# A change to a kernel

A Trainium2 kernel in raw Bass. Each change is traced through the code before it is run; then its result is given, and at the end why.

## The inputs

From the reference program:

~~~python
D_MODEL = 1024
BATCH = 1
SEQ = 256
DEPTH = 1
N_META = 16
CONV_WIDTH = 3
D_CONV = D_MODEL
CONV_GROUPS = 16
SB_HEAD_DIM = 64
SB_HEADS = 16
D_ATTN = SB_HEADS * SB_HEAD_DIM
N_BRANCH = 2
D_IN = 3 * D_CONV + 3 * D_ATTN + N_BRANCH * D_MODEL
D_FF = 2816
Q_BLOCK = 128
RMS_EPS = 1e-6
DEPTH_2 = 2
SSD_WIDTH = D_MODEL
SSD_HEAD_DIM = 64
SSD_HEADS = SSD_WIDTH // SSD_HEAD_DIM
SSD_GROUPS = 2
SSD_HEADS_PER_GROUP = SSD_HEADS // SSD_GROUPS
SSD_STATE = 64
SSD_CONV = 4
SSD_CHUNK = 128
SSD_CONV_DIM = SSD_WIDTH + 2 * SSD_GROUPS * SSD_STATE
GLA_HEADS = 8
GLA_VALUE_WIDTH = D_MODEL
GLA_KEY_WIDTH = D_MODEL // 2
GLA_HEAD_K = GLA_KEY_WIDTH // GLA_HEADS
GLA_HEAD_V = GLA_VALUE_WIDTH // GLA_HEADS
GLA_GATE_RANK = 16
GLA_GATE_NORMALIZER = 16.0
GLA_CHUNK = 64
EVEN_SPLITS = (SSD_WIDTH, SSD_CONV_DIM, SSD_HEADS, GLA_KEY_WIDTH, GLA_KEY_WIDTH, GLA_VALUE_WIDTH, GLA_GATE_RANK, GLA_VALUE_WIDTH)
EVEN_IN_WIDTH = sum(EVEN_SPLITS)
MOBA_HEADS = 16
MOBA_HEAD_DIM = 64
def setup_inputs(seed=0):
    out = dict(first_inputs(seed))
    for name, value in second_inputs(seed + 1).items():
        if name != "x":
            out[name + "_2"] = value
    return out
def setup_inputs(seed=0):
    import zlib
    import numpy as np
    out = dict(_drawn_inputs(seed))
    spreads = {}
    factors = {'b_gate': 7.532,
     'even_norm_2': 3.858,
     'even_conv_b_2': 6.131,
     'even_ssd_norm_2': 7.505,
     'even_gate_b_2': 5.795,
     'even_gla_norm_2': 8.0,
     'odd_norm_2': 8.0,
     'final_norm_2': 20.306,
     'even_d_skip_2': 22.345}
    for name, (base, spread) in spreads.items():
        noise = np.random.default_rng([zlib.crc32(name.encode()), seed]).standard_normal(out[name].shape)
        drawn = base * np.exp(spread * noise) if base else spread * noise
        out[name] = jnp.asarray(drawn.astype(out[name].dtype))
    for name, factor in factors.items():
        out[name] = (out[name] * factor).astype(out[name].dtype)
    return out
~~~

## The kernel

This version passes the check below. Parts that the changes do not touch are left out, as marked.

~~~python
from contextlib import ExitStack
import numpy as np
import concourse.bass as bass
from concourse import mybir
F32 = mybir.dt.float32
F32R = mybir.dt.float32r
I32 = mybir.dt.int32
ALU = mybir.AluOpType
ACT = mybir.ActivationFunctionType
AX_X = mybir.AxisListType.X
P = 128
D = 1024
KT = D // P
META = 16
L = 256
T = META + L
# ... lines 17 to 27 left out
CC = 256 + 128
# ... lines 29 to 88 left out
BPC = 8
CW = BPC * P
# ... lines 91 to 97 left out
NBLOCKS, NOUTS = _b, _o
NCHUNKS = NBLOCKS // BPC
assert NCHUNKS * BPC == NBLOCKS
# ... lines 101 to 104 left out
for _name, _n in (("g_pre_mix", 8), ("g_post_mix", 8), ("g_pre_ffn", 8), ("g_post_ffn", 8), ("even_norm", 8),
# ... lines 106 to 110 left out
RAW = 4
RING = 4
# ... lines 113 to 120 left out
def build(nc, xT, params, weights, masks, gate_w2, out, scratch):
    with ExitStack() as ctx:
# ... lines 123 to 125 left out
        def S(name):
            if name not in sems:
                sems[name] = ctx.enter_context(nc.semaphore(name))
            return sems[name]
        raw = sb("raw_weights", RAW * CW)
        whi = sb("weights_hi", RING * CW, F32R)
        wlo = sb("weights_lo", RING * CW, F32R)
        xhi_t = sb("x_hi", KT * T, F32R)
# ... lines 134 to 150 left out
        xhi, xlo, H = v3(xhi_t[:], KT), v3(xlo_t[:], KT), v3(h_t[:], KT)
# ... lines 152 to 255 left out
        mo = A9(2, L)
        fin = arena[:, 0:2 * KT * P].rearrange("p (c a b) -> p c a b", c=2, a=KT)
        SSB = 7
        def bank(n):
            return ps[:, n, :]
        def low_bank(i):
            return bank((4, 6)[i // 2])[:, L * (i % 2):L * (i % 2) + L]
        block = ctx.enter_context(nc.Block())
        class Steps:
            def __init__(self, eng, own):
                self.eng, self.own, self.n, self.last = eng, own, {}, None
            def sig(self, ins, name, k=1):
                ins.then_inc(S(name), k)
                self.n[name] = self.n.get(name, 0) + k
                self.last = (name, self.n[name])
                return ins
            def step(self, ins):
                return self.sig(ins, self.own)
            def settle(self):
                if self.last:
                    self.eng.wait_ge(S(self.last[0]), self.last[1])
        def need(eng, name, n):
            if n > 0:
                eng.wait_ge(S(name), n)
        freed = {}
        parts = 0
        for s_, i_, b_, n_ in STREAM:
            f = FIRST_BLOCK[s_, i_]
            for j in range(len(b_)):
                if (f + j) % BPC == BPC - 1:
                    if j == len(b_) - 1:
                        freed[(f + j) // BPC] = ("out_ready", FIRST_OUT[s_, i_] + n_)
                    elif n_ > 1:
                        parts += 1
                        freed[(f + j) // BPC] = ("chunk_read", parts)
                    else:
                        parts += 1
                        freed[(f + j) // BPC] = ("chunk_read", parts)
        def chunk_of(tile):
            f = FIRST_BLOCK[tile]
            return [c for c in range(f // BPC, (f + BLOCKS_OF[tile]) // BPC + 1)
                    if f <= c * BPC + BPC - 1 < f + BLOCKS_OF[tile]]
        taken = {}
        cnt = {}
        for s_, i_, b_, n_ in STREAM:
            name = {"v": "v_scaled", "gc": "gate_raw", "ga": "gate_raw", "pc": "conv_merged", "pa": "att_merged", "wo": "mout_ready",
                    "fd": "mout_ready", "fu": "u_ready", "fg": "ffn_y", "es": "small_ready", "ez": "z_half",
                    "eg": "z_half", "ev": "v_taken", "eb": "conv_in",
                    "ec": "conv_in", "ex": "conv_in", "eo1": "eo1_taken", "eo2": "h_ready", "mo": "h_ready", "mz": "mz_half"}.get(s_, "out_taken")
            for o in range(n_):
                if name == "h_ready" and s_ == "eo2" and i_ == 0:
                    cnt[name] = 2 * KT
                cnt[name] = cnt.get(name, 0) + 1
                taken[FIRST_OUT[s_, i_] + o] = (name, cnt[name])
        HALF = {t: n for n, t in enumerate((s_, i_) for s_, i_, b_, n_ in STREAM if s_ in ("eb", "ec", "ex", "ez", "eg"))}
        CONVS = [t for t in HALF if t[0] in ("eb", "ec", "ex")]
        K_TAKEN = [taken[FIRST_OUT["ek", p]][1] for p in range(4)]
        STORES = ((0, 0, 2), (0, 2, 5), (0, 5, KT), (1, 0, 4), (1, 4, KT))
        @block.sync
        def _(sp_):
            half = CW // 2
# ... lines 317 to 328 stand in the diff
                    sp_.dma_start(msk[:, EARLY_MASKS:MASK_COLS], masks[:, EARLY_MASKS:MASK_COLS]).then_inc(
                        S("load_late_masks"), 16)
                if c >= RAW:
                    sp_.wait_ge(S("lo_ready"), c - RAW + 1)
                s = c % RAW
                sp_.dma_start(raw[:, s * CW:(s + 1) * CW], weights[c]).then_inc(S(f"raw{s}"), 16)
            for n in (0, 2, 4):
                c, i0, i1 = STORES[n]
                sp_.wait_ge(S("final"), n + 1)
                sp_.dma_start(out[c, :, i0:i1, :], fin[:, c, i0:i1, :]).then_inc(S("stored"), 16)
            sp_.wait_ge(S("stored"), 16 * len(STORES))
        @block.gpsimd
        def _(pool):
            g = Steps(pool, "pool_step")
            g.sig(nc.gpsimd.memset(aw[:, 0, 0:L], 1.0), "zeroed")
            g.sig(nc.gpsimd.memset(keysT[:, :, T:3 * P], 0.0), "zeroed")
            g.sig(nc.gpsimd.memset(vals[:, 2, :], 0.0), "zeroed")
            g.sig(nc.gpsimd.memset(vturn[:, :, T:3 * P], 0.0), "zeroed")
            def add_squares(base, t0, count=KT - 1):
                for i in range(1, count):
                    pool.wait_ge(S("sq_ready"), base + i + 1)
                    g.settle()
                    ins = nc.gpsimd.tensor_tensor(sq[:, 0, t0:T], sq[:, 0, t0:T], sq[:, i, t0:T], ALU.add)
                    g.sig(ins, "sq_summed") if i == count - 1 else g.step(ins)
            add_squares(KT, TA)
            def ffn_scale(i):
                pool.wait_ge(S("gelu_ready"), i + 1)
                g.settle()
                g.sig(nc.gpsimd.tensor_tensor(fgl[:, i % 2, :], fgl[:, i % 2, :], rinv[:, META:T], ALU.mult),
                      "gelu_scaled")
            def ffn_low(i):
                pool.wait_ge(S("ffn_hi"), i + 1)
                g.settle()
                g.sig(nc.gpsimd.tensor_tensor(flo[:, i, :], fy[:, i % 2, :], fhi[:, i, :].bitcast(F32),
                                              ALU.subtract), "ffn_split")
            ffn_scale(0)
            ffn_scale(1)
            ffn_low(0)
            ffn_low(1)
            for i in range(2, FT):
                ffn_scale(i)
                if i > 2:
                    ffn_low(i - 1)
            ffn_low(FT - 1)
            for buf in (cT, scr2[:, :, 0:3], scans[:], qe, qg, sc):
                g.sig(nc.gpsimd.memset(buf, 0.0), "zeroed")
            add_squares(3 * KT, META)
            def ssd_weights(u):
                for h in (2 * u, 2 * u + 1):
                    pool.wait_ge(S("decay_exp"), h + 1)
                    g.settle()
                    g.sig(nc.gpsimd.tensor_tensor(dec[:, h % 4, :], dec[:, h % 4, :], cb[:, h // 8, :], ALU.mult),
                          "m_ready")
            def ssd_add(u):
                pool.wait_ge(S("sqy_ready"), u + 1)
                g.settle()
                g.sig(nc.gpsimd.tensor_tensor(sqacc, sqacc, sqy[:, u % 2, :], ALU.add), "sum_part")
            def gla_keys(p):
                k = p % 2
                pool.wait_ge(S("gla_exp"), p + 1)
                pool.wait_ge(S("out_taken"), K_TAKEN[p])
# ... lines 390 to 392 left out
            def gla_products(p):
# ... lines 394 to 397 left out
                for e in range(2):
                    rows = slice(64 * e, 64 * e + 64)
# ... lines 400 to 415 left out
            for p in range(4):
                if p:
                    ssd_weights(2 * p)
                else:
                    gla_args(0)
                if p:
                    gla_keys(p)
                else:
                    pool.wait_ge(S("gla_exp"), 1)
                gla_products(p)
                if p:
                    ssd_add(2 * p - 1)
                    ssd_weights(2 * p + 1)
                if p:
                    ssd_add(2 * p)
                if p < 3:
                    gla_args(p + 1)
            ssd_add(KT - 1)
            add_squares(5 * KT, META)
            add_squares(6 * KT, META)
        @block.scalar
        def _(act):
            a = Steps(act, "act_step")
            A = nc.scalar.activation
            def exp_and_ln():
                nc.scalar.preload_act_table_set("natural_log_exp_and_others")
            act.dma_start(prm[:], params).then_inc(S("load_params"), 16)
            exp_and_ln()
            nxt = [0]
            def split_hi():
                c = nxt[0]
                nxt[0] += 1
                if c >= NCHUNKS:
                    return
                act.wait_ge(S(f"raw{c % RAW}"), 16 * (c // RAW + 1))
                if c >= RING:
                    act.wait_ge(S(freed[c - RING][0]), freed[c - RING][1])
                    act.wait_ge(S("lo_ready"), c - RING + 1)
                s = c % RING
                a.sig(A(whi[:, s * CW:(s + 1) * CW], raw[:, (c % RAW) * CW:(c % RAW + 1) * CW], ACT.Copy), "hi_ready")
            def feed(tile):
                for _ in chunk_of(tile):
                    split_hi()
            def x_high_of(kt, gain, t0, base):
                act.wait_ge(S("h_ready"), base + kt + 1)
                a.sig(A(xhi[:, kt, t0:T], H[:, kt, t0:T], ACT.Copy, scale=pcol(gain, kt)), "x_hi")
                a.sig(A(sq[:, kt, t0:T], H[:, kt, t0:T], ACT.Square), "sq_ready")
            def x_high(gain, t0, base):
                for kt in range(KT):
                    x_high_of(kt, gain, t0, base)
            def inverse_rms(dst, width, total, nth, src=None, cols=None):
                act.wait_ge(S("sums_ready"), nth)
                src = bank(SSB)[:, 0:width] if src is None else src
                a.step(A(dst, src, ACT.Ln, scale=1.0 / total, bias=epsb))
                a.settle()
                a.sig(A(dst, dst, ACT.Exp, scale=-0.5), "rms_ready")
            epsb = mask("eps")
            one = mask("one")
            act.wait_ge(S("load_params"), 16)
            half = CW // 2
            def first_high(kt):
# ... lines 477 to 493 stand in the diff
            act.dma_start(gw2[:], gate_w2).then_inc(S("load_gate"), 16)
            for n in range(2):
                a.sig(A(sq[:, 4 * n:4 * n + 4, 0:T], H[:, 4 * n:4 * n + 4, 0:T], ACT.Square), "sq_ready", 4)
            feed(("k", 0))
            feed(("k", 1))
            act.wait_ge(S("load_masks"), 16)
            inverse_rms(rinv[:, 0:T], T, D, 1)
            for i in range(2, KT):
                feed(("k", i))
            def take_values_of(i):
                act.wait_ge(S("v_T"), i + 1)
                a.sig(A(vals[:, :, P * i:P * i + P], bank(4 + i % 2)[:, 0:3 * P].rearrange("p (t c) -> p t c", t=3),
                        ACT.Copy), "v_turned")
            for i in range(KT):
                feed(("v", i))
                if i:
                    take_values_of(i - 1)
            act.wait_ge(S("load_late_masks"), 16)
            a.sig(A(later, mask("neg_ones"), ACT.Copy), "neg_masks")
            a.sig(A(at_or_later, mask("neg_tri"), ACT.Copy), "neg_masks")
            def fail_high(p):
                for e in range(2):
                    act.wait_ge(S("f_ready"), 2 * p + e + 1)
                    a.sig(A(f_hi[:, e, :], fz[:, e, :], ACT.Copy), "f_hi")
            def softplus_part(p):
                act.wait_ge(S("z_ready"), p + 1)
                need(act, "f_ready", 2 * p)
                for e in range(2):
                    a.step(A(sp[:, e, :], bank(4 + e)[:, 0:ZC], ACT.Abs))
                for e in range(2):
                    act.wait_ge(S("act_step"), a.n["act_step"] - 1)
                    a.step(A(sp[:, e, :], sp[:, e, :], ACT.Exp, scale=-1.0))
                for e in range(2):
                    act.wait_ge(S("act_step"), a.n["act_step"] - 1 + e)
                    a.sig(A(sp[:, e, :], sp[:, e, :], ACT.Ln, bias=one), "sp_ready")
            def weights_of(p):
                need(act, "av_ready", p)
                for e in range(2):
                    act.wait_ge(S("loga_taken"), 2 * p + e + 1)
                    a.sig(A(aw[:, e, :], fz[:, e, :], ACT.Exp), "a_ready")
            def att_high(p):
                act.wait_ge(S("av_ready"), p + 1)
                a.sig(A(yhi[:, ATT, p, :], bank(6 + p % 2)[:, 0:NA], ACT.Copy), "att_hi")
            for p in range(KT):
                feed(("q", p))
                if p:
                    weights_of(p - 1)
                else:
                    take_values_of(KT - 1)
                feed(("c", p))
                softplus_part(p)
                feed(("h", p))
                fail_high(p)
                if p:
                    att_high(p - 1)
                feed(("b", p))
                act.wait_ge(S("conv_y"), p + 1)
                a.sig(A(yhi[:, CONV, p, :], bb[:, p % 2, :], ACT.Copy), "conv_hi")
            feed(("gc", 0))
            weights_of(KT - 1)
            for i in range(0, KT, 2):
# ... lines 555 to 564 left out
                for j in (i, i + 1):
                    feed(("pa", j))
                    act.wait_ge(S("merged_y"), j + 1)
                    a.sig(A(yhi[:, MERGED, j, :], mm1[:, j % 2, :], ACT.Copy), "merged_hi")
# ... lines 569 to 590 left out
            def ffn_tap(i):
                act.wait_ge(S("u_ready"), i + 1)
                a.sig(A(fcv[:, i % 2, :], fu[:, i % 2, 0:L], ACT.Copy, scale=pcol("conv_ffn", i)), "tap_ready")
# ... lines 594 to 597 left out
            def ffn_high(i):
                act.wait_ge(S("ffn_y"), i + 1)
                a.sig(A(fhi[:, i, :], fy[:, i % 2, :], ACT.Copy), "ffn_hi")
# ... lines 601 to 677 left out
            a.step(A(rcol[:, 0:1], bank(6)[:, 0:1], ACT.Copy))
            a.step(A(rcol[:, 1:2], bank(6)[:, P:P + 1], ACT.Copy))
            a.sig(A(tkc, bank(6)[:, 256:512].rearrange("p (a b) -> p a b", a=2), ACT.Copy), "tkc_ready")
# ... lines 681 to 683 left out
            def decays(u):
                act.wait_ge(S("spread"), 16 * (u + 1))
                need(act, "y_ready", u - 1)
                for h in (2 * u, 2 * u + 1):
                    for t in range(2):
                        w_ = slice(0, L) if t == 0 else slice(L, CC)
                        a.step(A(dec[:, h % 4, w_], bc[:, h % 2, P * t:L], ACT.Relu,
# ... lines 691 to 697 left out
            def take_values(p):
                need(act, "gla_o", p - 1)
                for o in range(2):
                    n = FIRST_OUT["ev", p] + o
                    act.wait_ge(S("out_ready"), n + 1)
                    a.sig(A(vb[:, p % 2, o, :], bank(BANK_OF[n])[:, 0:L], ACT.Copy, scale=rcol[:, o:o + 1]), "v_taken")
            def take_keys(p):
                act.wait_ge(S("klT_ready"), p + 1)
                need(act, "kv_ready", p - 1)
                a.sig(A(klt[:, p % 2].rearrange("p a b -> p (a b)"), bank(6)[:, 0:L], ACT.Copy), "klt_ready")
            def ssd_high(u):
                act.wait_ge(S("yz_ready"), u + 1)
                need(act, "sum_part", u - 2)
                a.sig(A(ehi[:, u, :], xs[:, u, :], ACT.Copy, scale=pcol("ssd_norm", u)), "ye_hi")
# ... lines 712 to 734 left out
            def gla_high(p):
                for h in (2 * p, 2 * p + 1):
                    act.wait_ge(S("gla_og"), h + 1)
                    a.sig(A(ehi[:, KT + h, :], gs[:, h % 4, :], ACT.Copy), "go_hi")
# ... lines 739 to 818 left out
            def prob_copy(j):
                act.wait_ge(S("p_T"), j + 1)
                need(act, "m_av", j)
                for e in range(2):
                    a.sig(A(prT[:, e, :], bank(4 + 2 * (j % 2) + e)[:, 0:CC], ACT.Copy), "p_taken")
            def m_high(j):
                act.wait_ge(S("mo_ready"), j + 1)
                a.sig(A(ehi[:, j, :], mo[:, j % 2, :], ACT.Copy), "mo_hi")
# ... lines 827 to 836 left out
                    j = i - MZ_LAG
                    feed(("mz", j))
                    act.wait_ge(S("mz_half"), j + 1)
                    a.sig(A(mzs[:, j % 4, :], mz[:, j % 2, :], ACT.Tanh), "mz_tanh")
            prob_copy(KT - 1)
            m_high(KT - 1)
            exp_and_ln()
            for i in range(KT - 1):
                feed(("mo", i))
                act.wait_ge(S("h_ready"), 3 * KT + i + 1)
                a.sig(A(sq[:, i, META:T], H[:, i, META:T], ACT.Square), "sq_ready")
                a.sig(A(fin[:, :, i, :], H[:, i, META:T].rearrange("p (c t) -> p c t", c=2), ACT.Copy,
                        scale=pcol("final_norm", i)), "gained")
            feed(("mo", KT - 1))
            for c in range(2):
                w_ = slice(META + P * c, META + P * c + P)
                act.wait_ge(S("h_ready"), 3 * KT + KT + c)
                a.sig(A(sq[:, KT - 1, w_], H[:, KT - 1, w_], ACT.Square), "sq_ready")
            for c in range(2):
                w_ = slice(META + P * c, META + P * c + P)
                a.sig(A(fin[:, c, KT - 1, :], H[:, KT - 1, w_], ACT.Copy, scale=pcol("final_norm", KT - 1)), "gained")
                inverse_rms(rinv[:, w_], P, D, 8 + c, bank((SSB, 6)[c])[:, 0:P])
            for n in (1, 3):
                c, i0, i1 = STORES[n]
                act.wait_ge(S("final"), n + 1)
                act.dma_start(out[c, :, i0:i1, :], fin[:, c, i0:i1, :]).then_inc(S("stored"), 16)
            act.wait_ge(S("stored"), 16 * len(STORES))
        @block.vector
        def _(dve):
            d = Steps(dve, "dve_step")
            V = nc.vector
            nxt = [0]
            TT, STT, TS = V.tensor_tensor, V.scalar_tensor_tensor, V.tensor_scalar
            def split_lo():
                c = nxt[0]
                nxt[0] += 1
                if c >= NCHUNKS:
                    return
                dve.wait_ge(S("hi_ready"), c + 1)
                s = c % RING
                d.sig(TT(wlo[:, s * CW:(s + 1) * CW], raw[:, (c % RAW) * CW:(c % RAW + 1) * CW],
                         whi[:, s * CW:(s + 1) * CW].bitcast(F32), ALU.subtract), "lo_ready")
            def feed(tile):
                for _ in chunk_of(tile):
                    split_lo()
            def result(tile, o=0, width=NA):
                n = FIRST_OUT[tile] + o
                dve.wait_ge(S("out_ready"), n + 1)
                return bank(BANK_OF[n])[:, 0:width]
            def x_low_of(kt, gain, t0, base):
                dve.wait_ge(S("x_hi"), base + kt + 1)
                d.sig(STT(out=xlo[:, kt, t0:T], in0=H[:, kt, t0:T], scalar=pcol(gain, kt),
                          in1=xhi[:, kt, t0:T].bitcast(F32), op0=ALU.mult, op1=ALU.subtract), "x_split")
            def x_low(gain, t0, base):
                for kt in range(KT):
                    x_low_of(kt, gain, t0, base)
            dve.wait_ge(S("load_params"), 16)
            half = CW // 2
            def half_low(c, n):
                dve.wait_ge(S("hi_ready" if n else "hi_half"), c + 1)
                w_ = slice(c * CW + n * half, c * CW + n * half + half)
# ... lines 898 to 910 stand in the diff
            def square_sum(base, t0):
                dve.wait_ge(S("sq_ready"), base + KT)
                d.step(TT(sq[:, 0:4, t0:T], sq[:, 0:4, t0:T], sq[:, 4:8, t0:T], ALU.add))
                d.settle()
                d.step(TT(sq[:, 0:2, t0:T], sq[:, 0:2, t0:T], sq[:, 2:4, t0:T], ALU.add))
                d.settle()
                d.sig(TT(sq[:, 0, t0:T], sq[:, 0, t0:T], sq[:, 1, t0:T], ALU.add), "sq_total")
            square_sum(0, 0)
            feed(("k", 0))
            feed(("k", 1))
            dve.wait_ge(S("rms_ready"), 1)
            for i in range(KT):
                r = result(("k", i), 0, T)
                d.sig(TT(keysT[:, i, 0:T], r, rinv[:, 0:T], ALU.mult), "out_taken")
                if i >= 2:
                    feed(("k", i))
            dve.wait_ge(S("zeroed"), 4)
            for i in range(KT):
                r = result(("v", i), 0, T)
                need(dve, "v_T", i - 1)
                d.sig(TT(vturn[:, i % 2, 0:T], r, rinv[:, 0:T], ALU.mult), "v_scaled")
                feed(("v", i))
            def two_edges(t, at):
                return t[:, at:at + 2 * NA].rearrange("p (s c) -> p s c", s=2)[:, :, 0:ZC - NA]
            def fail(h):
                dve.wait_ge(S("sp_ready"), h + 1)
                need(dve, "a_ready", h - 1)
                d.settle()
                d.step(STT(out=fz[:, h % 2, :], in0=bank(4 + h % 2)[:, 0:ZC], scalar=0.0, in1=sp[:, h % 2, :],
                           op0=ALU.max, op1=ALU.add))
                d.settle()
                edge = two_edges(arena, fz_at + (h % 2) * ZC)
                d.sig(TT(edge, edge, two_edges(msk, MASKS["stick"][0]), ALU.mult), "f_ready")
            def log_weight(h):
                dve.wait_ge(S("loga_ready"), h + 1)
                d.settle()
                d.sig(STT(out=fz[:, h % 2, :], in0=bank(4 + h % 2)[:, 0:ZC], scalar=0.0, in1=mask("stick_neg"),
                          op0=ALU.min, op1=ALU.add), "loga_taken")
            def fail_low(p):
                for e in range(2):
                    dve.wait_ge(S("f_hi"), 2 * p + e + 1)
                    d.sig(TT(f_lo[:, e, :], fz[:, e, :], f_hi[:, e, :].bitcast(F32), ALU.subtract), "f_lo")
            def att_low(p):
                dve.wait_ge(S("att_hi"), p + 1)
                d.sig(TT(ylo[:, ATT, p, :], bank(6 + p % 2)[:, 0:NA], yhi[:, ATT, p, :].bitcast(F32), ALU.subtract),
                      "att_split")
            def conv_low(p):
                dve.wait_ge(S("conv_hi"), p + 1)
                d.sig(TT(ylo[:, CONV, p, :], bb[:, p % 2, :], yhi[:, CONV, p, :].bitcast(F32), ALU.subtract),
                      "conv_split")
            dve.wait_ge(S("load_late_masks"), 16)
            for p in range(KT):
                r = result(("q", p), 0, NA)
                need(dve, "z_ready", p - 1)
                d.sig(STT(out=qpair[:, p % 2, TA:T], in0=r, scalar=0.125, in1=rinv[:, TA:T],
                          op0=ALU.mult, op1=ALU.mult), "out_taken")
                if p:
                    log_weight(2 * p - 2)
                    log_weight(2 * p - 1)
                    feed(("b", p - 1))
                feed(("q", p))
# ... lines 972 to 1048 left out
            def post_norm(nth, gain_post, gain_pre, base, t0):
                dve.wait_ge(S("rms_ready"), nth)
                d.settle()
                def low(kt):
                    dve.wait_ge(S("x_hi"), base + kt + 1)
# ... lines 1054 to 1140 left out
            def z_full(tile, dst, src=None, name="dve_step", rows=slice(0, P)):
# ... lines 1142 to 1218 left out
            def gla_norm(p):
                dve.wait_ge(S("gla_rms"), p + 1)
                for hh in range(2):
                    w_ = slice(L * hh, L * hh + L)
                    ins = STT(out=orv[:, w_], in0=bank(6)[:, w_], scalar=pcol("gla_norm"), in1=orv[:, w_],
# ... lines 1224 to 1237 left out
            for g_ in range(2):
                r = slice(64 * g_, 64 * g_ + 64)
# ... lines 1240 to 1340 left out
            residual("eo2", lambda kt: x_low_of(kt, "odd_norm", META, 3 * KT))
# ... lines 1342 to 1359 left out
            def scores_max(j):
                dve.wait_ge(S("s_ready"), j + 1)
                for h in (2 * j, 2 * j + 1):
                    s_, t_ = pr[:, h % 4, :], mst[:, h % 4, :]
                    b_ = bank(4 + 2 * (j % 2) + h % 2)
                    for t in range(2):
                        w_ = slice(0, P) if t == 0 else slice(P, CC)
                        ins = V.tensor_tensor_reduce(out=s_[:, w_], in0=b_[:, w_], in1=mask("causal_neg")[:, w_],
# ... lines 1368 to 1370 left out
            def normalise(j):
# ... lines 1372 to 1376 left out
                for h in (2 * j, 2 * j + 1):
                    s_, t_ = pr[:, h % 4, :], mst[:, h % 4, :]
                    for t in range(2):
                        w_ = slice(0, P) if t == 0 else slice(P, CC)
                        ins = TS(s_[:, w_], s_[:, w_], t_[:, 6 + t:7 + t], None, ALU.mult)
# ... lines 1382 to 1431 left out
            feed(("mo", KT - 1))
            r = result(("mo", KT - 1), 0, L)
            for c in range(2):
                w_ = slice(META + P * c, META + P * c + P)
                d.sig(TT(H[:, KT - 1, w_], r[:, P * c:P * c + P], H[:, KT - 1, w_], ALU.add), "h_ready")
            for n, (c, i0, i1) in enumerate(STORES):
                rc = rL[:, P * c:P * c + P].unsqueeze(1).to_broadcast([P, i1 - i0, P])
                dve.wait_ge(S("gained"), KT + c)
                dve.wait_ge(S("rms_ready"), 8 + c)
                d.sig(TT(fin[:, c, i0:i1, :], fin[:, c, i0:i1, :], rc, ALU.mult), "final")
        @block.tensor
        def _(pe):
            n_sig = {}
            mm, tr = nc.tensor.matmul, nc.tensor.transpose
            ident = mask("identity")
            ones = mask("ones")[:, 0:P]
            def bank_free(n):
                if EARLIER[n] is not None:
                    pe.wait_ge(S(taken[EARLIER[n]][0]), taken[EARLIER[n]][1])
            def project(tile, hi, lo, a, b, ready=None, toks=None):
                f, nb, no = FIRST_BLOCK[tile], BLOCKS_OF[tile], FIRST_OUT[tile]
                for o in range(OUTS_OF[tile]):
                    bank_free(no + o)
                step = 1 if toks is None else nb // KT
                for j in range(0, nb, step):
                    c, kt = (f + j) // BPC, j // step
                    at = (c % RING) * CW + ((f + j) % BPC) * P
                    if c < 2 and j == 0:
                        pe.wait_ge(S("lo_half"), c + 1)
                    elif c < 2 and j == BPC // 2:
                        pe.wait_ge(S("lo_ready"), c + 1)
                    elif (f + j) % BPC == 0 or j == 0:
                        pe.wait_ge(S("lo_ready"), c + 1)
                    if ready is not None:
                        ready(kt)
                    first, last = j == 0, j + step >= nb
                    outs = [None] if toks is None else toks
                    for o, tok in enumerate(outs):
                        for n, (w_, x_) in enumerate(((whi, hi), (whi, lo), (wlo, hi))):
                            wt = w_[:, at:at + step * P]
                            s0, s1 = first and n == 0, last and n == 2
                            if tok is None:
                                ins = mm(bank(BANK_OF[no])[:, 0:b - a], wt, x_[:, kt, a:b], start=s0, stop=s1)
                            else:
                                t0, t1 = tok
                                ins = mm(bank(BANK_OF[no + o])[0:t1 - t0, 0:step * P], x_[:, kt, t0:t1], wt,
                                         start=s0, stop=s1)
                        if last:
                            ins.then_inc(S("out_ready"), 1)
                    if (f + j + step) % BPC == 0 and not last:
                        ins.then_inc(S("chunk_read"), 1)
            def project_together(tiles, hi, lo, spans, ready_hi, ready_lo, after=None):
                for tile in tiles:
                    bank_free(FIRST_OUT[tile])
                for kt in range(KT):
                    ready_hi(kt)
                    for passes in (((whi, hi), (wlo, hi)), ((whi, lo),)):
                        if len(passes) == 1:
                            ready_lo(kt)
                        for tile, (a, b) in zip(tiles, spans):
                            f, no = FIRST_BLOCK[tile], FIRST_OUT[tile]
# ... lines 1493 to 1499 stand in the diff
                                         start=kt == 0 and n == 0 and len(passes) == 2,
                                         stop=kt == KT - 1 and len(passes) == 1)
                            if kt == KT - 1 and len(passes) == 1:
                                ins.then_inc(S("out_ready"), 1)
                    if after is not None:
                        after(kt)
            def total(nth, t0):
                pe.wait_ge(S("sq_total"), nth)
                mm(bank(SSB)[:, 0:T - t0], ones, sq[:, 0, t0:T], start=True, stop=True).then_inc(S("sums_ready"), 1)
            def out_sums(nth, base, t0):
                pe.wait_ge(S("sq_summed"), nth)
                mm(bank(SSB)[:, 0:T - t0], ones, sq[:, 0, t0:T], start=True, stop=False)
                pe.wait_ge(S("sq_ready"), base + KT)
                mm(bank(SSB)[:, 0:T - t0], ones, sq[:, KT - 1, t0:T], start=False, stop=True).then_inc(
                    S("sums_ready"), 1)
            def x_ready(base):
                return lambda kt: pe.wait_ge(S("x_split"), base + kt + 1)
            def rinv_by_token(starts, nth):
                pe.wait_ge(S("rms_ready"), nth)
                for n, (t0, t1) in enumerate(starts):
                    ins = tr(bank(6)[0:t1 - t0, P * n:P * n + P], rinv[:, t0:t1], ident)
                return ins
            toksL = [(META, META + P), (META + P, T)]
# ... lines 1523 to 1530 stand in the diff
            for i in range(3, KT):
                project(("k", i), xhi, xlo, 0, T)
            def turn_values(i):
                pe.wait_ge(S("v_scaled"), i + 1)
                need(pe, "v_turned", i - 1)
                for t in range(3):
                    ins = tr(bank(4 + i % 2)[:, P * t:P * t + P], vturn[:, i % 2, P * t:P * t + P], ident)
                ins.then_inc(S("v_T"), 1)
            for i in range(KT):
                project(("v", i), xhi, xlo, 0, T)
                if i:
                    turn_values(i - 1)
            def scores(p):
                pe.wait_ge(S("out_taken"), Q_TAKEN[p])
                need(pe, "loga_taken", 2 * p)
                for n, (c0, k0, t0) in enumerate(SEG):
                    for e in range(2):
                        rows = slice(64 * e, 64 * e + 64)
                        ins = mm(bank(4 + e)[:, c0:c0 + T - t0], keysT[rows, p, k0:k0 + P], qpair[rows, p % 2, t0:T],
                                 start=n == 0, stop=n == 2, skip_group_check=True)
                ins.then_inc(S("z_ready"), 1)
            def survive(p):
                pe.wait_ge(S("neg_masks"), 2)
                c1, c2 = SEG[1][0], SEG[2][0]
                for n, part in enumerate((f_hi, f_lo)):
                    for e in range(2):
                        pe.wait_ge(S("f_lo" if n else "f_hi"), 2 * p + e + 1)
                        zb, f_ = bank(4 + e), part[:, e, :]
                        at = (4 + e) * 512 + 256 - TA
                        both = ps[:].rearrange("p b c -> p (b c)")[:, at:at + 2 * (c1 + TA - 128)].rearrange(
                            "p (s c) -> p s c", s=2)[:, :, 0:ZC - c2]
                        mm(zb[:, 0:ZC], at_or_later, f_, start=False, stop=False, skip_group_check=True)
                        mm(zb[:, 128 - TA:NA], later, f_[:, c1:c2], start=False, stop=False, skip_group_check=True)
                        ins = mm(both, later, f_[:, c2:ZC].unsqueeze(1).to_broadcast([P, 2, ZC - c2]), start=False,
                                 stop=n == 1, skip_group_check=True)
                        if n == 1:
                            ins.then_inc(S("loga_ready"), 1)
            def attend(p):
                pe.wait_ge(S("a_ready"), 2 * p + 2)
                need(pe, "att_split", p - 1)
                for n, (c0, k0, t0) in enumerate(SEG):
                    for e in range(2):
                        rows = slice(64 * e, 64 * e + 64)
                        h = 2 * p + e
                        ins = mm(bank(6 + p % 2)[rows, t0 - TA:NA], vals[:, n, 64 * h:64 * h + 64],
                                 aw[:, e, c0:c0 + T - t0], start=n == 0, stop=n == 2, skip_group_check=True)
                ins.then_inc(S("av_ready"), 1)
            Q_TAKEN = [taken[FIRST_OUT["q", p]][1] for p in range(KT)]
            pe.wait_ge(S("zeroed"), 3)
            for p in range(KT):
                project(("q", p), xhi, xlo, TA, T)
                if p == 0:
                    turn_values(KT - 1)
                if p:
                    survive(p - 1)
                project(("c", p), xhi, xlo, TC, T)
                if p == 0:
                    pe.wait_ge(S("v_turned"), KT)
                scores(p)
                project(("h", p), xhi, xlo, TC, T)
# ... lines 1591 to 1616 left out
            project_together([("wo", i) for i in range(3)], yhi[:, MERGED], ylo[:, MERGED], [(0, NA)] * 3,
# ... lines 1618 to 1623 left out
            project_together([("fu", 0), ("fg", 0), ("fu", 1)], xhi, xlo, [(TA, T), (META, T), (TA, T)],
                             lambda kt: pe.wait_ge(S("x_hi"), KT + kt + 1), x_ready(KT))
# ... lines 1626 to 1634 left out
            project_together([("es", 0), ("eb", 0), ("ec", 0)], xhi, xlo, [(META, T)] * 3,
                             lambda kt: pe.wait_ge(S("x_hi"), 2 * KT + kt + 1), x_ready(2 * KT))
# ... lines 1637 to 1667 left out
            def ssd_heads(u):
                pe.wait_ge(S("xd_ready"), u + 1)
                for h in (2 * u, 2 * u + 1):
                    pe.wait_ge(S("m_ready"), h + 1)
                    rows = slice(64 * (h % 2), 64 * (h % 2) + 64)
# ... lines 1673 to 1693 left out
            def gla_kv(p):
# ... lines 1695 to 1697 left out
                for n in range(3):
                    rows = slice(64 * (n % 2), 64 * (n % 2) + 64)
# ... lines 1700 to 1763 left out
            project_together([("eo1", i) for i in range(3)], ehi, elo, [(0, L)] * 3,
# ... lines 1765 to 1774 left out
            project(("mk", 0), xhi, xlo, META, T, x_ready(3 * KT))
# ... lines 1776 to 1783 left out
            def m_scores(j):
                pe.wait_ge(S("out_taken"), MQ[j])
                need(pe, "mo_ready", j - 1)
                for t in range(2):
                    for e in range(2):
                        rows = slice(64 * e, 64 * e + 64)
# ... lines 1790 to 1799 left out
            def m_attend(j):
                pe.wait_ge(S("p_taken"), 2 * j + 2)
                b_ = bank(4 + 2 * (j % 2))
                for t, (c0, c1) in enumerate(((0, L), (L, CC))):
                    for e in range(2):
                        h, rows = 2 * j + e, slice(64 * e, 64 * e + 64)
# ... lines 1806 to 1825 left out
            project_together([("mo", i) for i in range(together)], ehi, elo, [(0, L)] * together,
# ... lines 1827 to 1869 left out
def kernel(**inputs):
# ... lines 1871 to 1879 left out
    weights = np.empty((NCHUNKS, P, CW), np.float32)
    b = 0
    for _, _, blocks, _ in STREAM:
        for name, kt, col in blocks:
            weights[b // BPC, :, (b % BPC) * P:(b % BPC) * P + P] = mats[name][kt * P:kt * P + P, col:col + P]
# ... lines 1885 to 1892 left out
    for name, key in (("g_pre_mix",) * 2, ("g_post_mix",) * 2, ("g_pre_ffn",) * 2, ("g_post_ffn",) * 2,
# ... lines 1894 to 1904 left out
    arrays = {"xT_in": xT, "params_in": prm, "weights_in": weights, "masks_in": mask_array(), "gate_w2_in": gw}
# ... lines 1906 to 1912 left out
~~~

## The check

Each version is built for the chip and then run in the instruction-level simulator with its race detector on. The run must end, and the outputs must be finite and agree with the reference within bounds. A version can fail by a data race, a semaphore race, a deadlock, NaN or inf, wrong values, a read of memory that it has not written, or a refusal by the build. The simulator fills memory that was never written with NaN and refuses most reads of bytes that still belong to an earlier tile.

## Change 1, to the kernel above

~~~diff
--- before.py
+++ after.py
@@ -317,12 +317,17 @@
             cuts = (0, 2 * T, 4 * T, KT * T)
             def load_x(n):
                 sp_.dma_start(h_t[:, cuts[n]:cuts[n + 1]], xT[:, cuts[n]:cuts[n + 1]]).then_inc(S(f"load_x{n}"), 16)
-            sp_.dma_start(raw[:, 0:half], weights[0, :, 0:half]).then_inc(S("load_half"), 16)
+            def load_half(c, n):
+                sp_.dma_start(raw[:, c * CW + n * half:c * CW + n * half + half],
+                              weights[c, :, n * half:n * half + half]).then_inc(S(f"raw{c}" if n else f"load_half{c}"), 16)
+            load_half(0, 0)
             load_x(0)
+            load_half(1, 0)
             load_x(1)
-            sp_.dma_start(raw[:, half:CW], weights[0, :, half:CW]).then_inc(S("raw0"), 16)
+            load_half(0, 1)
+            load_half(1, 1)
             load_x(2)
-            for c in range(1, NCHUNKS):
+            for c in range(2, NCHUNKS):
                 if c == RAW:
                     sp_.dma_start(msk[:, 0:EARLY_MASKS], masks[:, 0:EARLY_MASKS]).then_inc(S("load_masks"), 16)
                 if c == 2 * RAW:
@@ -477,17 +482,20 @@
                 if kt in (0, 2, 4):
                     act.wait_ge(S(f"load_x{kt // 2}"), 16)
                 a.sig(A(xhi[:, kt, 0:T], H[:, kt, 0:T], ACT.Copy, scale=pcol("g_pre_mix", kt)), "x_hi")
-            act.wait_ge(S("load_half"), 16)
-            a.sig(A(whi[:, 0:half], raw[:, 0:half], ACT.Copy), "hi_half")
-            for kt in range(4):
-                first_high(kt)
-            act.wait_ge(S("raw0"), 16)
-            a.sig(A(whi[:, half:CW], raw[:, half:CW], ACT.Copy), "hi_ready")
+            def half_high(c, n):
+                act.wait_ge(S(f"raw{c}" if n else f"load_half{c}"), 16)
+                w_ = slice(c * CW + n * half, c * CW + n * half + half)
+                a.sig(A(whi[:, w_], raw[:, w_], ACT.Copy), "hi_ready" if n else "hi_half")
+            half_high(0, 0)
+            first_high(0)
+            first_high(1)
+            half_high(1, 0)
+            first_high(2)
+            first_high(3)
+            half_high(0, 1)
+            half_high(1, 1)
             for kt in range(4, KT):
                 first_high(kt)
-            act.wait_ge(S("raw1"), 16)
-            a.sig(A(whi[:, CW:CW + half], raw[:, CW:CW + half], ACT.Copy), "hi_half")
-            a.sig(A(whi[:, CW + half:2 * CW], raw[:, CW + half:2 * CW], ACT.Copy), "hi_ready")
             nxt[0] = 2
             for _ in range(RING - 2):
                 split_hi()
@@ -898,13 +906,15 @@
                 d.sig(TT(wlo[:, w_], raw[:, w_], whi[:, w_].bitcast(F32), ALU.subtract),
                       "lo_ready" if n else "lo_half")
             half_low(0, 0)
-            for kt in range(4):
+            for kt in range(2):
+                x_low_of(kt, "g_pre_mix", 0, 0)
+            half_low(1, 0)
+            for kt in range(2, 4):
                 x_low_of(kt, "g_pre_mix", 0, 0)
             half_low(0, 1)
+            half_low(1, 1)
             for kt in range(4, KT):
                 x_low_of(kt, "g_pre_mix", 0, 0)
-            half_low(1, 0)
-            half_low(1, 1)
             nxt[0] = 2
             for _ in range(RING - 2):
                 split_lo()
@@ -1493,7 +1503,9 @@
                             assert f % BPC == 0 and BLOCKS_OF[tile] == KT == BPC
                             c = f // BPC
                             at = (c % RING) * CW + kt * P
-                            if kt == 0 and len(passes) == 2:
+                            if c < 2 and kt == 0 and len(passes) == 2:
+                                pe.wait_ge(S("lo_half"), c + 1)
+                            elif kt == (BPC // 2 if c < 2 else 0) and len(passes) == 2:
                                 pe.wait_ge(S("lo_ready"), c + 1)
                             for n, (w_, x_) in enumerate(passes):
                                 ins = mm(bank(BANK_OF[no])[:, 0:b - a], w_[:, at:at + P], x_[:, kt, a:b],
@@ -1523,8 +1535,9 @@
             pe.wait_ge(S("zeroed"), 1)
             for _ in range(6):
                 mm(bank(6)[:, 0:L], aw[:, 0, 0:P], aw[:, 0, 0:L], start=True, stop=True)
-            project(("k", 0), xhi, xlo, 0, T, x_ready(0))
-            for i in range(1, 3):
+            project_together([("k", 0), ("k", 1)], xhi, xlo, [(0, T)] * 2, lambda kt: pe.wait_ge(S("x_hi"), kt + 1),
+                             x_ready(0))
+            for i in range(2, 3):
                 project(("k", i), xhi, xlo, 0, T)
             pe.wait_ge(S("load_masks"), 16)
             total(1, 0)
~~~

### Trace

1. Hunks in the order of the diff.
   - Sync: chunks 0 and 1, each in two halves, go through `load_half(c, n)`. Touched: `raw` slots 0 and 1, new semaphores `load_half0` and `load_half1`, and `raw0`, `raw1`. The chunk loop starts at 2.
   - Scalar: `half_high(c, n)` replaces the written-out copies and is interleaved with `first_high`. Touched: `whi` slots 0 and 1, `hi_half`, `hi_ready`.
   - Vector: the `half_low` calls are reordered among `x_low_of`. Touched: `wlo`, `lo_half`, `lo_ready`, `x_split`.
   - `project_together`: for c < 2 it waits on `lo_half` at kt 0 and on `lo_ready` at kt 4.
   - Tensor: `("k", 0)` and `("k", 1)` run together over (0, T), and `("k", 2)` alone.

2. DMA ranges. CW = 1024 and half = 512. `load_half(0,0)` writes raw 0:512, (1,0) writes 1024:1536, (0,1) writes 512:1024 and (1,1) writes 1536:2048. These are disjoint and cover slots 0 and 1. The sources are `weights[c, :, n*512:n*512+512]`, so shapes match. The loop from c = 2 fills slot 2, and c = 4 returns to slot 0. No chunk is skipped or loaded twice.

3. Could one load semaphore be fed by two loads in flight? `load_half0` and `load_half1` take one DMA each. `raw0` takes 16 from (0,1), then 16 from c = 4, which is issued after `sp_.wait_ge(S("lo_ready"), c - RAW + 1)`, that is lo_ready >= 1. That value comes from `half_low(0, 1)`, behind `hi_ready` 1, behind ACT's wait raw0 >= 16. `raw1` has 16, then 32 from c = 5 behind lo_ready >= 2, which needs hi_ready 2 and raw1 >= 16. `split_hi` for c = 4 and 5 waits `16 * (c // RAW + 1)` = 32. The totals agree, and the Trainium skill's warning (DMA page) about two DMAs in flight sharing a semaphore does not apply.

4. Is the old `load_half` semaphore still waited on? Its only printed wait was the removed `act.wait_ge(S("load_half"), 16)`. The new wait is `f"load_half{c}"`, the same string that the loader increments. `half` is defined in the sync, scalar and vector bodies before use.

5. Scalar order and counts:
   - `half_high(0,0)`: hi_half 1
   - first_high 0, 1: x_hi 1, 2
   - `half_high(1,0)`: hi_half 2
   - first_high 2, 3: x_hi 3, 4
   - `half_high(0,1)`: hi_ready 1
   - `half_high(1,1)`: hi_ready 2
   - first_high 4 to 7: x_hi 5 to 8

   The cuts 0, 2T, 4T, 8T put kt 0 and 1 in load_x0, kt 2 and 3 in load_x1, and kt 4 to 7 in load_x2. The waits at kt 0, 2, 4 therefore cover every `H` read. Then `nxt[0] = 2`, and two `split_hi` calls make hi_ready 3 and 4.

6. Vector order: `half_low(0,0)` waits hi_half 1 and gives lo_half 1. x_low 0 and 1 wait x_hi 1 and 2. `half_low(1,0)` waits hi_half 2 and gives lo_half 2. x_low 2 and 3 follow. `half_low(0,1)` waits hi_ready 1 and gives lo_ready 1. `half_low(1,1)` waits hi_ready 2 and gives lo_ready 2. x_low 4 to 7 give x_split 5 to 8. Each wait names exactly the slice that is read: with n = 1 the range begins at c*1024+512, written by the `hi_ready` copy. Raw bytes reach DVE through the ACT copy, which waited on their DMA. Nothing here waits on a later item of the scalar order.

7. Could PE read a half that is not yet split? At kt 0, tile k0 takes lo_half >= 1. Tile k1 has c = 1, if its first block is 8; the block tables are left out, but the printed assert demands a whole chunk and the old scalar code already fed chunk 1 by halves next. It takes lo_half >= 2. Columns `at` = 0, 128, 256, 384 in each slot for kt 0 to 3 lie inside the first 512. At kt 4 (BPC // 2) the waits are lo_ready >= 1 and >= 2, and kt 4 to 7 use columns 512 to 1023. The conditional parses as `kt == (4 if c < 2 else 0)`, so later callers with c >= 2 still wait at kt 0. The waits sit in the two-pass branch, which runs before the single pass `(whi, lo)` of the same kt.

8. Activations. `ready_hi` waits x_hi >= kt+1 before `xhi[:, kt]`, and `x_ready(0)` waits x_split >= kt+1 before `xlo[:, kt]`. At kt 7 both need 8, and both reach 8. The `("k", 2)` project passes no ready function and comes later on PE, after those waits.

9. Accumulation. `start` is true only at kt 0, n 0 of the two-pass group, once per tile. The sequence is whi·hi, wlo·hi, whi·lo, then the same for kt 1 onward, with `stop` on whi·lo at kt 7. The sum has the same three products per kt as `project`, merely interleaved. Width T = 272 is under 512 fp32. Two open groups that both start in one bank and quadrant would be wrong, since the Trainium skill (PSUM page) says a second `first_mm` clears the other group's bits; k0 and k1 both start and write all 128 partitions. Bank assignment is left out, but other calls run three consecutive outputs together, and k0 to k2 must all finish before `total(1, 0)` permits any `out_taken`. With k0 and k1 in one bank, the passing code would already have stalled in `bank_free` for k1. The banks therefore differ.

10. Could `bank_free` for k1 now block before k0 runs? By the same argument, k1 and k2 had no predecessor to wait for before `rms_ready` 1, so `EARLIER` is None for both. The warm-up matmuls write bank 6 on the same PE queue, and matmuls complete in program order.

11. Slot release. `freed[0]` is ("out_ready", 1) and `freed[1]` is ("out_ready", 2), since each k tile ends on its chunk's last block. In the joint call, k0's last matmul at kt 7 raises out_ready to 1 and k1's raises it to 2. After out_ready 1, no matmul reads slot 0 any more, while k1 still reads slot 1, which is guarded by 2. Does `chunk_read` lose an increment? `project` gives it only under `not last`, and these tiles end with last, so none existed. The ACT overwrite of `whi` slot 0 waits out_ready 1 and lo_ready 1. The `wlo` overwrite follows hi_ready 5.

12. Deadlock. PE's k0+k1 needs only lo_half 2, lo_ready 2, x_hi 8 and x_split 8, and all come before the first ACT wait on PE, `feed(("k", 0))` at c = 4. ACT then needs out_ready 1 and 2, which the joint call gives. k2 needs lo_ready 3, from the `split_lo` after `nxt[0] = 2`. `total(1, 0)` needs sq_total 1, and DVE's `square_sum(0, 0)` precedes its feeds. The masks load at c = 4 needs lo_ready 1. No cycle appears.

13. DVE reads of the k0 bank use `result(("k", 0), 0, T)` behind out_ready 1 and rms_ready 1. The latter comes after PE has passed k2, so no matmul is then in the k0 or k1 bank, and reuse by k3 onward goes through `bank_free`.

14. Weighing. No fault was met. The riskiest new access is PE's read of the second halves of chunk 1 (`whi` and `wlo` columns 1536:2048) at kt 4 to 7. It is closed by the `lo_ready` wait of c + 1 = 2 at kt 4, fed by `half_low(1, 1)`. What remains is the left-out bank and block tables and one extra semaphore name. The forecast is that the version passes.

Verdict before the run: it passes the check (chance of passing: 95 in 100).

### Result

The version passed the check. It also gave the right result on a Trainium2 chip.

## Why change 1 passed

A near version failed with a semaphore race:

~~~text
SemaphoreRace: Activation (I-919) waits for semaphore $100 load_half >= 16, which can be met by SP (I-52) (incremented it to 16) and also by SP (I-54) (incremented it to 32): on hardware the wait may pass after either.
~~~

From that version to this one:

~~~diff
--- before.py
+++ after.py
@@ -320,5 +320,5 @@
             def load_half(c, n):
                 sp_.dma_start(raw[:, c * CW + n * half:c * CW + n * half + half],
-                              weights[c, :, n * half:n * half + half]).then_inc(S(f"raw{c}" if n else "load_half"), 16)
+                              weights[c, :, n * half:n * half + half]).then_inc(S(f"raw{c}" if n else f"load_half{c}"), 16)
             load_half(0, 0)
             load_x(0)
@@ -484,5 +484,5 @@
                 a.sig(A(xhi[:, kt, 0:T], H[:, kt, 0:T], ACT.Copy, scale=pcol("g_pre_mix", kt)), "x_hi")
             def half_high(c, n):
-                act.wait_ge(S(f"raw{c}" if n else "load_half"), 16 if n else 16 * (c + 1))
+                act.wait_ge(S(f"raw{c}" if n else f"load_half{c}"), 16)
                 w_ = slice(c * CW + n * half, c * CW + n * half + half)
                 a.sig(A(whi[:, w_], raw[:, w_], ACT.Copy), "hi_ready" if n else "hi_half")
~~~

The easiest place to break is the load of the two first halves. `load_half(0, 0)` and `load_half(1, 0)` are both issued by SP with no wait between them, so both can be in flight at once. Here each increments its own semaphore, `f"load_half{c}"`, and ACT waits for `f"load_half{c}"` >= 16, which only one DMA can meet.

In the near version both incremented `"load_half"`, and `half_high(0, 0)` waited for `16 * (c + 1)` = 16. The message names SP I-52 (to 16) and SP I-54 (to 32) as both able to meet that wait; they are the first-half loads of chunks 0 and 1, the only two DMAs that increment it. The rule comes from the message and the Trainium skill's DMA page: a DMA adds its 16 in parts from engines that finish independently, so parts of the second can fill the count before the first has landed.

`raw0` and `raw1` do get a second DMA each, but SP issues it behind `lo_ready` >= 1 or 2, which follows ACT's wait on the first 16. On PE, `lo_half` >= c + 1 at kt 0 and `lo_ready` >= c + 1 at kt 4 guard the two halves of each slot.

The trace in hindsight. The forecast was right. Step 3 decided it: it asked whether two loads in flight feed one semaphore, and closed it with one DMA per `load_half{c}` and the `lo_ready` guard before the reuse of `raw0` and `raw1`. Step 7 closed the PE reads of half-split slots. One sentence of step 12 is false: the masks load at c = 4 does not need `lo_ready` 1, because the code issues it before the `sp_.wait_ge(S("lo_ready"), c - RAW + 1)` of that iteration. The finding of no cycle is not affected, since the load waits for less than the step says. Steps 7, 9 and 10 rest on left-out tables: k1 starting at block 8, distinct banks for k0 and k1, and no earlier output for either. The run raised no fault over these, and the printed assert in `project_together` holds the whole-chunk layout. Step 14 ranked the PE read of chunk 1's second half as riskiest; the near version failed instead at the first-half load, which step 3 had covered.

To carry over. When one DMA load is split into several issued without a wait between them, check that no two in flight increment the same semaphore that a wait reads at an intermediate count, and that a reused semaphore's next DMA is issued only after the wait on the previous one, or after the increments which that wait counts.
